# A change to a kernel

A Trainium2 kernel in raw Bass. Each change is traced through the code before it is run; then its result is given, and at the end why.

## The inputs

From the reference program:

~~~python
D_MODEL = 1024
BATCH = 1
SEQ = 256
DEPTH = 1
CHUNK = 64
Q_BLOCK = 128
HEAD_DIM = 64
N_HEADS_SB = 8
N_HEADS_FOX = 8
D_SB = N_HEADS_SB * HEAD_DIM
D_FOX = N_HEADS_FOX * HEAD_DIM
N_BRANCH = 2
IN_SIZES = (D_SB, D_SB, D_SB, D_SB,
            D_FOX, D_FOX, D_FOX, D_FOX,
            N_HEADS_FOX,
            N_BRANCH * D_MODEL)
D_IN = sum(IN_SIZES)
EPS = 1e-6
NEG_BIG = -1e30
D_MIX = D_MODEL
D_ATTN = D_MIX // 2
D_CONV = D_MIX - D_ATTN
N_HEADS = D_ATTN // HEAD_DIM
N_KV = 2
HPG = N_HEADS // N_KV
KV_DIM = N_KV * HEAD_DIM
N_MIX_GROUPS = D_MIX // HEAD_DIM
CONV_WIDTH = 3
CMP_LEN = 32
CMP_STRIDE = 16
CMP_HIDDEN = 256
SLC_LEN = 64
N_SELECT = 16
WINDOW = 512
N_BUCKETS = 32
MAX_DISTANCE = 128
N_GROUPS = 8
EXPERTS_PER_GROUP = 8
N_EXPERTS = N_GROUPS * EXPERTS_PER_GROUP
TOP_K = 2
D_EXPERT = D_MODEL // 2
MOE_BLOCK = 128
FORCED_SCORE = 1e4
N_IN = D_ATTN + 6 * KV_DIM + 3 * N_HEADS + 3 * D_CONV
_drawn_inputs = setup_inputs
def setup_inputs(seed=0):
    out = dict(first_inputs(seed))
    for name, value in second_inputs(seed + 1).items():
        if name != "x":
            out[name + "_2"] = value
    return out
def setup_inputs(seed=0):
    import zlib
    import numpy as np
    out = dict(_drawn_inputs(seed))
    spreads = {}
    factors = {'b_ada': 2.997,
     'norm_g': 5.418,
     'b_gate': 8.0,
     'b_ada_2': 3.965,
     'norm1_w_2': 5.784,
     'q_norm_w_2': 8.0,
     'k_norm_w_2': 8.0,
     'cmp_pos_k_2': 8.0,
     'cmp_pos_v_2': 3.098,
     'out_norm_w_2': 7.397,
     'norm2_w_2': 7.453,
     'b_group_2': 8.0,
     'b_expert_2': 8.0}
    for name, (base, spread) in spreads.items():
        noise = np.random.default_rng([zlib.crc32(name.encode()), seed]).standard_normal(out[name].shape)
        drawn = base * np.exp(spread * noise) if base else spread * noise
        out[name] = jnp.asarray(drawn.astype(out[name].dtype))
    for name, factor in factors.items():
        out[name] = (out[name] * factor).astype(out[name].dtype)
    return out
~~~

## The kernel

This version passes the check below. Parts that the changes do not touch are left out, as marked.

~~~python
from contextlib import ExitStack
import numpy as np
import concourse.bass as bass
from concourse import mybir
ALU = mybir.AluOpType
ACT = mybir.ActivationFunctionType
F32 = mybir.dt.float32
I32 = mybir.dt.int32
AX = mybir.AxisListType.X
P = 128
T = 256
TI = T // P
D = 1024
DC = D // P
HD = 64
H = 8
W5 = 512
EPS = 1e-6
NEG = -1e30
QSCALE = HD ** -0.5
NCMP = (T - 32) // 16 + 1
# ... lines 22 to 25 left out
ROUNDS = MAIN + 2 * T // SLOTS // ITEMS
# ... lines 27 to 29 left out
BROWS = 16
HTV_LAST = 4
FIRST_BANKS = (0, 1, 2, 5)
GROUPS = 3
AHEAD = 2
# ... lines 35 to 42 stand in the diff
def constants():
    p = np.arange(P)[:, None]
    f = np.arange(P)[None, :]
    blocks = [p == f, (p + f >= 0) / 32.0, p >= f, p <= f, p < f, p >= 0 * f, p > f, f + 0 * p,
# ... lines 47 to 53 stand in the diff
    return np.concatenate([np.asarray(b, np.float32) for b in blocks], 1)
def bucket_onehot():
    dist = 255 - np.arange(BM)
    n = np.maximum(dist, 0)
    nf = np.maximum(n, 1).astype(np.float32)
    large = 16 + (np.log(nf / np.float32(16)) / np.float32(np.log(8.0)) * np.float32(16)).astype(np.int32)
    b = np.where(n < 16, n, np.minimum(large, 31))
    b = np.where(dist < 0, 32, b)
    return (np.arange(33)[:, None] == b[None, :]).astype(np.float32)
def build(nc, t, out):
    with ExitStack() as ctx:
        def sb(name, cols, dt=F32, parts=P):
            return ctx.enter_context(nc.sbuf_tensor(name, [parts, cols], dt))
        def sem(name):
            return ctx.enter_context(nc.semaphore(name))
# ... lines 69 to 75 stand in the diff
        x = sb("x_sb", TI * D)
        flex = sb("flex", 4096)
        hT, zS, PT = flex[:, 0:DC * T], flex[:, 2048:2816], flex[:, 2816:3584]
        hoT_all = sb("hoT", BM)
        hoT = hoT_all[0:33, :]
# ... lines 81 to 86 left out
        Pb = sb("Pb", 2 * 384)
        R = sb("R", 384)
        U = sb("U", 2 * 384)
# ... lines 90 to 101 left out
        fl = sb("fl", 6 * 16)
# ... lines 103 to 114 left out
        def cc(o, n=P, parts=P):
            return cst[0:parts, o:o + n]
        IDN = cc(C_ID)
        def ar(o, n):
            return arena[:, o:o + n]
        qT = [ar(0, 1024), ar(2048, 1024)]
        kT = [ar(1024, 1024), ar(3072, 1024)]
        vv = [ar(4096, 1024), ar(5120, 1024)]
# ... lines 123 to 130 stand in the diff
        qkT = ar(6272, 1536)
        kvd = ar(7808, 1024)
        vS = ar(8832, 512)
        X = ar(9344, 1024)
        Hh = ar(10368, 512)
        HE = ar(10880, 512)
        HTk = ar(11392, 64)
        HTv = ar(11456, 512)
        kc = ar(11968, 128)
        kcT = ar(16000, 32)
        Vbd = ar(12112, 512)
        Pc = ar(12624, 512)
        PcT = ar(13136, 512)
        bgt = ar(13648, 1024)
        cu = ar(14672, 1024)
        bR = arena[0:8, 15360:15360 + BM]
        Sc = ar(15696, 256)
        G3 = ar(15952, 48)
        cw0 = ar(4736, 1024)
        cw1 = ar(7808, 1024)
        cw2 = ar(9344, 1024)
        sq = hT
        xe = ar(0, 1024)
        hE = ar(1024, 512)
        hA = ar(1536, 512)
        actT = ar(2048, 512)
        ye = ar(2560, 1024)
        sel, wsel, wc = (U[:, k * 256:(k + 1) * 256] for k in range(3))
        rL = Pb[:, 0:144]
        rE, rO1, rO2, rA = (Pb[:, 144 + k * P:144 + (k + 1) * P] for k in range(4))
        cmpi = Pb[:, 656:736]
# ... lines 162 to 167 left out
        def mslot(q):
# ... lines 169 to 174 left out
            return arena[:, (8192, 12288, 4096)[q - 2]:(8192, 12288, 4096)[q - 2] + 4096]
        def ahead_of(j, e, n):
            homes = [grow[:, 0:W5], grow[:, W5:D], ar(3584, W5), hoT_all[:, 0:W5], cst[:, C_S1:C_S1 + W5], wr[:, 0:W5]]
            homes += [spare[:, k * W5:(k + 1) * W5] for k in range(6)]
            homes += [grow[:, D:D + W5], grow[:, D + W5:2 * D], wrs[:, 0:W5], mod2p[:]]
            return homes[8 * j + 2 * e + n]
# ... lines 181 to 188 stand in the diff
        top_in = [sem(f"top_in{q}") for q in range(2)]
        h0_a, h0_v = sem("h0_a"), sem("h0_v")
        ring_in = [sem(f"ring_in{s}") for s in range(RING)]
        mring_in = [sem(f"mring_in{s}") for s in range(2 * ITEMS)]
        mring_free = sem("mring_free")
        first_in = [sem(f"first_in{j}") for j in range(3)]
        last_in = [sem(f"last_in{j}") for j in range(3)]
        second_free, third_in = sem("second_free"), sem("third_in")
        first_free, t_y, t_ye = sem("first_free"), sem("t_y"), sem("t_ye")
        (ld_id, ld_cst, ld_x, ld_rowsA, ld_rowsB, ld_rows1, ld_small, ld_grow, ld_pool, st_pool, st_out) = [
            sem(n) for n in ("ld_id", "ld_cst", "ld_x", "ld_rowsA", "ld_rowsB", "ld_rows1", "ld_small", "ld_grow",
                             "ld_pool", "st_pool", "st_out")]
        (ms_done, xn_done, xt_done, hta_done, htv_done, ab_done, mod_raw, cols_tr, c1_ok, colB_ok,
         c2_e, c2_ok, ab_ok, ab2_ok) = [
            sem(n) for n in ("ms_done", "xn_done", "xt_done", "hta_done", "htv_done", "ab_done",
                             "mod_raw", "cols_tr", "c1_ok", "colB_ok", "c2_e", "c2_ok", "ab_ok", "ab2_ok")]
        unit_done = [sem("unit_done0"), sem("unit_done1")]
        unit_free = [sem("unit_free0"), sem("unit_free1")]
        (misc_done, misc_free, mod_ok, mod2_sum, tr_done, tr_free, e_sig) = [
            sem(n) for n in ("misc_done", "misc_free", "mod_ok", "mod2_sum", "tr_done", "tr_free", "e_sig")]
        (st_half, st_z, st_zc, st_ln, st_L, st_Lm, st_c, st_w, st_pv) = [
            sem(n) for n in ("st_half", "st_z", "st_zc", "st_ln", "st_L", "st_Lm", "st_c", "st_w", "st_pv")]
        (fx_u, fx_z, fx_m, fx_p, fx_r, fx_fs, fx_sc, fx_pv) = [
            sem(n) for n in ("fx_u", "fx_z", "fx_m", "fx_p", "fx_r", "fx_fs", "fx_sc", "fx_pv")]
        names = ("f_e f_l f_lf ya_ok mg_ok x_ok sq_ok qk_ok cp_T cp_X cp_h cp_e cp_H cp_w2 cp_v cp_k cp_z cp_s "
                 "cp_x cp_p cp_n cv_w cv_w2 rb_ok pad_ok att_ok ld_bg bg_ok").split()
        (f_e, f_l, f_lf, ya_ok, mg_ok, x_ok, sq_ok, qk_ok, cp_T, cp_X, cp_h, cp_e, cp_H, cp_w2, cp_v, cp_k, cp_z,
         cp_s, cp_x, cp_p, cp_n, cv_w, cv_w2, rb_ok, pad_ok, att_ok, ld_bg, bg_ok) = [sem(n) for n in names]
# ... lines 217 to 222 stand in the diff
            sem(n) for n in ("m_sel", "m_wsel", "m_d", "m_xe", "m_e", "m_a", "m_at", "m_atc", "m_ye", "m_cb", "m_cbf",
                             "m_wt", "m_wc", "m_ch")]
        dve_ch, act_ch = sem("dve_chain"), sem("act_chain")
        def colchunk(w, c0, n=W5):
            return w[:, c0:c0 + n].rearrange("(c p) n -> p c n", p=P), (DC, n)
        w_in, w_in2 = t["w_in"][0], t["w_in_2"][0]
        ada, ada2 = t["w_ada"][0], t["w_ada_2"][0]
        ada_home = [ar(8192 * (1 - h), 8192).rearrange("p (c s n) -> p c s n", c=DC, s=2) for h in range(2)]
# ... lines 231 to 238 left out
        for w in (t["w_o_sb"][0], t["w_o_fox"][0]):
            chunks.append((w.rearrange("(c p) n -> p c n", p=P), (4, 1024)))
# ... lines 241 to 245 left out
        for w in (t["cmp_k_w1_2"][0], t["cmp_v_w1_2"][0]):
            chunks.append((w.rearrange("(j p) n -> p j n", p=P), (16, 256)))
# ... lines 248 to 258 left out
            a, b = chunks[n][1]
            return ringv(n)[:, 0:a * b].rearrange("p (a b) -> p a b", a=a)
        def unit_read(u):
            return unit_done[u % 2], u // 2 + 1
# ... lines 263 to 269 stand in the diff
        def rows(ap, c0, n):
            return bass.AP(tensor=ap.tensor, offset=ap.offset + c0, ap=[[0, P], [1, n]])
        def early(tile):
            return tile.rearrange("p (b n) -> p b n", b=2)[:, :, 0:256]
        def late(tile):
            return tile.rearrange("p (b n) -> p b n", b=2)[:, :, 256:384]
        Z_early = ps[:, 2, :].rearrange("p (b n) -> p b n", b=2)
        Z_late = ps[:, 3, 0:256].rearrange("p (b n) -> p b n", b=2)
        def diag(tile):
            return bass.AP(tensor=tile.tensor, offset=tile.offset, ap=[tile.ap[0], [256, 2], [1, P]])
# ... lines 280 to 309 left out
        def zb(buf, b):
            return buf[:, b * 384:(b + 1) * 384]
# ... lines 312 to 315 left out
        JA, JB = PT[:, 0:W5], Pb[:, 0:W5]
        block = ctx.enter_context(nc.Block())
        @block.sync
        def _(sp):
            sp.dma_start(cst[:, 0:2 * P], t["constants"][:, 0:2 * P]).then_inc(ld_id, 16)
# ... lines 321 to 329 left out
            for n in [mod2(0), proj(2), mod2(1)] + list(range(RING + 1, NCH)):
                if n >= RING:
                    sp.wait_ge(*read_by[n - RING])
                sp.dma_start(cview(n), chunks[n][0]).then_inc(ring_in[n % RING], 16)
            w1, w3, w2 = t["w1_2"][0], t["w3_2"][0], t["w2_2"][0]
            def load(half, g, e, expert):
                slots, _ = group_of(half, g)
                q = slots[e]
                w = (w1, w3, w2)[g][bass.ds(expert, 1)] if not isinstance(expert, int) else (w1, w3, w2)[g][expert:expert + 1]
# ... lines 339 to 351 left out
            first = [[read_by[NCH - 4]], [read_by[NCH - 3]], out_of_arena, [], [],
                     [read_by[NCH - 2]], [read_by[NCH - 1]], [(r_lg, 2)]]
            for g in range(2):
                for e in range(ITEMS):
# ... lines 356 to 358 left out
                    if g == 1 and e == 0:
                        sp.wait_ge(st_pool, ST_WR)
# ... lines 361 to 397 left out
            with sp.If(n_over > 0):
                with sp.Fori(PAIRS, ALL_PAIRS) as k:
                    pair(k, [sp.value_load(ids[0:1, bass.ds((k - PAIRS) * (2 * ITEMS) + e, 1)], min_val=0, max_val=NE - 1)
# ... lines 401 to 412 left out
        def _(pe):
            used = [0]
            units = [0]
            misc = [0]
# ... lines 417 to 425 left out
            def misc_bank():
                if misc[0]:
                    pe.wait_ge(misc_free, misc[0])
                misc[0] += 1
# ... lines 430 to 433 left out
            def mod_product(n, bank, done):
                chunk_in(n)
                for c in range(DC):
                    j = c % 4
                    mm = pe.matmul(ps[32 * j:32 * j + 32, bank, :], c32[:, c * 32:(c + 1) * 32], cview(n)[:, c, :],
                                   start=c < 4, stop=c >= 4, skip_group_check=True)
                mm.then_inc(done, 1)
            def keep_clock(n, bank):
                for _ in range(n):
                    pe.matmul(ps[:, bank, 0:256], IDN, cst[:, 0:256], start=True, stop=True)
            def to_features(src3, i, k):
                pe.wait_ge(xn_done, k)
                for c in range(DC):
                    mm = pe.transpose(ps[:, (2, 5)[i] + c // 4, (c % 4) * P:(c % 4 + 1) * P],
                                      src3[:, i, c * P:(c + 1) * P], IDN)
# ... lines 449 to 451 left out
            pe.transpose(ps[:, 7, 0:40], rowsA[0:40, :], cst[0:40, C_ID:C_ID + 40]).then_inc(cols_tr, 1)
            pe.wait_ge(c1_ok, 1)
            def first_modulation(h, k):
                pe.wait_ge(ada_in[h][k], 16)
                for c in (2 * k, 2 * k + 1):
                    for j in range(4):
                        mm = pe.matmul(ps[32 * j:32 * j + 32, 4, 0:256], c32[:, c * 32:(c + 1) * 32],
                                       ada_home[h][:, c, j // 2, (j % 2) * 256:(j % 2 + 1) * 256],
                                       start=c == 0, stop=c == DC - 1, skip_group_check=True)
                if k == 3:
                    mm.then_inc(mod_raw, 1)
            def first_columns(h):
                pe.wait_ge(mod_ok, h + 1)
                for m in range(2):
                    mm = pe.matmul(ps[:, 4, m:8:2], modt[:, m * P:(m + 1) * P], cst[:, C_ID:C_ID + P:32],
                                   start=True, stop=True, skip_group_check=True)
# ... lines 468 to 474 left out
            def first_unit(u, h, between=None):
# ... lines 476 to 481 left out
                for m2 in range(2):
# ... lines 483 to 485 left out
                    for c in range(4 * h, 4 * h + 4):
                        if u == 0 and m2 == 0:
                            first_ready(c)
                        mm = pe.matmul(ps[:, FIRST_BANKS[u], m2 * 256:(m2 + 1) * 256], cview(n)[:, c, o:o + P],
                                       hT3[:, c, :], start=c == 0 and m2 == 0, stop=c == DC - 1, skip_group_check=True)
# ... lines 491 to 508 left out
            pe.transpose(ps[:, 7, 0:116], rowsB[0:116, :], cst[0:116, C_ID:C_ID + 116]).then_inc(cols_tr, 1)
            def stationary_unit(n, half, between=None, moving=hT3, kc_=DC):
                b = unit_bank()
                for m2 in range(2):
                    if between is not None and m2 == 1:
                        between()
                    for c in range(kc_):
                        mm = pe.matmul(ps[:, b, m2 * 256:(m2 + 1) * 256],
                                       cview(n)[:, c, (2 * half + m2) * P:(2 * half + m2 + 1) * P],
                                       moving[:, c, :], start=c == 0, stop=c == kc_ - 1, skip_group_check=True)
                mm.then_inc(unit_done[b], 1)
            def token_unit(lhs3, i, rhs, kc_, n=W5, between=None):
                b = unit_bank()
                for c in range(kc_):
                    if between is not None and c == kc_ // 2:
                        between()
                    mm = pe.matmul(ps[:, b, 0:n], lhs3[:, c, i * P:(i + 1) * P], rhs[:, c, :],
                                   start=c == 0, stop=c == kc_ - 1, skip_group_check=True)
                mm.then_inc(unit_done[b], 1)
            def f_logits(i):
                if i == 0:
                    misc_bank()
                for c in range(DC):
                    mm = pe.matmul(ps[:, 7, i * 8:(i + 1) * 8], hT3[:, c, i * P:(i + 1) * P],
# ... lines 533 to 547 stand in the diff
                pe.wait_ge(mod2_sum, q + 1)
                if q in (4, 5):
                    mm = pe.matmul(ps[:, 7, :], cc(C_ONE), part[:], start=True, stop=True)
                elif 6 <= q < 10:
                    lo = 64 * (q % 2)
                    for c in range(DC):
                        mm = pe.matmul(ps[lo:lo + 64, 7, c:c + 1], part[:, c::DC], cst[:, C_ONE:C_ONE + 1],
                                       start=True, stop=True)
                else:
                    for m in range(4):
                        mm = pe.matmul(ps[:, 7, m:m + 1], part[:, m * P:(m + 1) * P], cst[:, C_ONE:C_ONE + 1],
                                       start=True, stop=True)
                mm.then_inc(misc_done, 1)
            def stick_scores(m):
                if m == 0:
                    pe.wait_ge(ld_cst, 16)
                    pe.wait_ge(unit_free[0], 2)
                    pe.wait_ge(unit_free[1], 2)
                else:
                    pe.wait_ge(st_w, m)
                kw = dict(stop=False, skip_group_check=True)
                for first in range(2):
# ... lines 570 to 572 left out
                    mm = pe.matmul(Z_early[:, b0, :], k0[:, 0:P], q0, start=first == 0, **kw)
                    mm2 = pe.matmul(Z_late[:, b1, :], k1[:, P:T], q1[:, P:T], start=first == 0, **kw)
                    if first == 0:
                        mm.then_inc(st_half, 1)
                        mm2.then_inc(st_half, 1)
                        pe.wait_ge(st_half, 2 * m + 2)
                mm.then_inc(st_z, 1)
                mm2.then_inc(st_z, 1)
# ... lines 581 to 593 stand in the diff
                pe.matmul(ps[:, 6, h * HD:(h + 1) * HD], w[:, blocks[1]:blocks[1] + P], v0, start=start0,
                          stop=False, skip_group_check=True)
                return pe.matmul(ps[:, 6, h * HD:(h + 1) * HD], w[:, blocks[2]:blocks[2] + P], v1, start=False,
                                 stop=False, skip_group_check=True)
            def pair_pv(w, v, m, start):
                o = (m % 2) * 256
                for j in range(2):
                    for b in range(2):
                        h = 2 * m + b
                        mm = pe.matmul(ps[64 * b:64 * b + 64, 5 + m // 2, o + j * P:o + 256], v[:, j, h * HD:(h + 1) * HD],
                                       w[:, b * 384 + j * 256:b * 384 + 256 + j * P], start=start and j == 0, stop=j == 1,
                                       skip_group_check=True)
                return mm
            def stick_pv(m):
# ... lines 608 to 614 stand in the diff
                    pe.wait_ge(unit_free[0], 6)
                    pe.wait_ge(unit_free[1], 6)
                    pe.wait_ge(st_w, 4)
                else:
                    pe.wait_ge(fx_m, 2 * m)
                kw = dict(skip_group_check=True)
                kq = [(kT3[1][64 * b:64 * b + 64, m, :], qT3[1][64 * b:64 * b + 64, m, :]) for b in range(2)]
# ... lines 622 to 628 stand in the diff
                for c in range(3):
                    mm = pe.transpose(ps[:, 4, c * P:(c + 1) * P], zb(Pb, b)[:, c * P:(c + 1) * P], IDN)
                mm.then_inc(tr_done, 1)
            def fox_pv(m):
                if m == 0:
# ... lines 634 to 637 left out
                pair_pv(PT, v3[1], m, m % 2 == 0).then_inc(fx_pv, 1)
# ... lines 639 to 649 left out
            for u in range(3, 26):
# ... lines 651 to 660 left out
                    if q not in (2, 6):
                        stationary_unit(n, half, between)
                    else:
                        token_unit(hT3, half, cview(n), DC, between=between)
                if u == 3:
# ... lines 666 to 673 stand in the diff
                    fox_pv(u // 2 - 8)
                if u in (14, 16, 18, 20):
                    fox_scores(u // 2 - 7)
                if u in (15, 17, 19, 21):
                    fox_transposes(u - 15)
            def gate_row(k):
                misc_bank()
                if k % 2 == 0:
                    mod_product(ADAG + k // 2, 7, misc_done)
                else:
                    pe.matmul(ps[:, 7, :], cc(C_INV), modt[:], start=True, stop=True).then_inc(misc_done, 1)
            def rel_bias(n0, n1):
                misc_bank()
                pe.matmul(ps[0:8, 7, 0:n1 - n0], rbx[0:33, :], hoT[0:33, n0:n1], start=True,
                          stop=True).then_inc(misc_done, 1)
# ... lines 689 to 719 left out
            def qk_transposes(i):
                pe.wait_ge(qk_ok, i + 1)
                for blocks in (range(4), range(4, 6)):
                    tr_bank()
                    for c in blocks:
                        mm = pe.transpose(ps[:, 4, (c % 4) * P:(c % 4 + 1) * P],
                                          QK4[:, i, 2 * c:2 * c + 2, :].rearrange("p h d -> p (h d)"), IDN)
# ... lines 727 to 737 left out
            for kv in range(2):
                for g in range(2):
                    for i in range(TI):
                        mm = pe.transpose(ps[:, 2 + kv, g * 256 + i * P:g * 256 + (i + 1) * P],
                                          kvd6[:, i, kv, g, :, :].rearrange("p a d -> p (a d)"), IDN)
# ... lines 743 to 751 left out
            def attn_scores(w):
                m, a = w // 2, w % 2
                if w:
                    pe.wait_ge(fx_m, 8 + 2 * w)
                qk = [(qkT3[64 * g:64 * g + 64, m, :], qkT3[64 * g:64 * g + 64, 4 + a, :]) for g in range(2)]
                for g, (q, k) in enumerate(qk):
                    pe.matmul(ps[:, 2 + g, 0:P], q[:, 0:P], k[:, 0:P], start=True, stop=False, skip_group_check=True)
                for g, (q, k) in enumerate(qk):
                    pe.matmul(ps[:, 2 + g, P:384], q[:, P:T], k[:, 0:T], start=False, stop=True,
                              skip_group_check=True).then_inc(fx_z, 1)
            attn_tr = {}
            def attn_pv(w, g):
                m, a = w // 2, w % 2
                pe.wait_ge(tr_free, attn_tr[2 * w + g] + 1)
                pv(zb(PT, g), vS4[:, a, 0, g * HD:(g + 1) * HD], vS4[:, a, 1, g * HD:(g + 1) * HD], 4 * g + m,
# ... lines 767 to 770 left out
            def features_shift():
                pe.wait_ge(misc_free, misc[0])
                pe.wait_ge(wsh_ok, 1)
                for c in range(DC):
                    mm = pe.matmul(ps[:, 7, 144:216], cc(C_ONE), wrs[:, c * 72:(c + 1) * 72], start=c == 0,
# ... lines 776 to 779 left out
            for w in range(10):
                if w == 1:
                    pe.wait_ge(cp_X, 4)
                    pe.wait_ge(misc_free, misc[0])
# ... lines 784 to 788 left out
                if w == 7:
                    pe.wait_ge(cv_w, 4)
                    for i in range(TI):
                        b = unit_bank()
                        terms = [(C_S1, 1, i), (C_S2, 0, i)] + ([(C_S1C, 1, 0), (C_S2C, 0, 0)] if i else [])
                        for k, (o, wi, i2) in enumerate(terms):
                            mm = pe.matmul(ps[:, b, :], cc(o), cwp[wi][:, i2, :], start=k == 0,
# ... lines 796 to 826 left out
                if w == 4:
                    pe.wait_ge(cp_k, 1)
                    tr_bank()
                    pe.transpose(ps[:, 4, 0:16], kc[0:16, :], cst[0:16, C_ID:C_ID + 16]).then_inc(tr_done, 1)
                    k_tr = trs[0]
                if w == 5:
                    pe.wait_ge(misc_free, misc[0])
# ... lines 834 to 868 left out
            for n in range(2):
                chunk_in(WO2 + n)
                for c in range(4, DC):
                    pe.matmul(ps[:, banks[n], :], hT3[:, c, 0:P], cview(WO2 + n)[:, c, :], start=c == 4, stop=False,
                              skip_group_check=True)
# ... lines 874 to 877 left out
            for n in range(2):
                for c in range(4):
                    mm = pe.matmul(ps[:, banks[n], :], hT3[:, c, 0:P], cview(WO2 + n)[:, c, :], start=False, stop=c == 3,
                                   skip_group_check=True)
# ... lines 882 to 901 left out
            for c in range(DC):
                if c == 4:
                    pe.wait_ge(ld_pool, LD_WR)
# ... lines 905 to 928 left out
            pe.matmul(ps[:, 7, RK + 64:RK + P], cc(C_LT), A3[:, 1, :], start=False, stop=True).then_inc(r_rk, 1)
# ... lines 930 to 944 left out
            def round_(k, half, first=False, last=False, second=False):
# ... lines 946 to 955 left out
                for g in range(2):
# ... lines 957 to 968 left out
                    for c in range(DC):
# ... lines 970 to 975 left out
                        for e in range(ITEMS):
                            mm = pe.matmul(ps[32 * e:32 * e + 32, g, :], xe3[:, c, 32 * e:32 * e + 32],
                                           mslot(slots[e])[:, c * W5:(c + 1) * W5], start=c == 0, stop=c == DC - 1,
                                           skip_group_check=True)
# ... lines 980 to 984 left out
                for j in range(4):
                    mm = pe.transpose(ps[:, 6, j * P:(j + 1) * P], hA[:, j::4], IDN)
# ... lines 987 to 992 left out
                for j in range(4):
                    if first and j < AHEAD:
                        pe.wait_ge(first_in[j], 16 * 2 * ITEMS)
                    elif j < 3 and (first or last):
                        pe.wait_ge((first_in if first else last_in)[j], 16 * ITEMS)
                    elif j == 3 or j == 0:
                        for q in slots:
                            pe.wait_ge(mring_in[q], landed(k, fill))
                    for n in range(2):
                        for e in range(ITEMS):
                            o = (j - AHEAD if first else j) * D + n * W5
                            w = ahead_of(j, e, n) if first and j < AHEAD else mslot(slots[e])[:, o:o + W5]
                            mm = pe.matmul(ps[32 * e:32 * e + 32, 2 + n, :], actT3[:, j, 32 * e:32 * e + 32], w,
                                           start=j == 0, stop=j == 3, skip_group_check=True)
# ... lines 1007 to 1040 left out
        def _(act):
# ... lines 1042 to 1053 left out
            def to_hT(a, i, k, bank=(2, 5)):
                act.wait_ge(xt_done, k)
                for c in range(4):
# ... lines 1057 to 1059 left out
                    elif a[1] is None:
# ... lines 1061 to 1077 left out
            act.activation(colB[:, 120:128], colB[:, 0:8], ACT.Exp, scale=-1.0).then_inc(c2_e, 1)
            def unit_wait(u):
                act.wait_ge(unit_done[u % 2], u // 2 + 1)
            def unit_copy(u):
# ... lines 1082 to 1086 left out
                elif q in (1, 5):
# ... lines 1088 to 1096 left out
                squares(JA, x3[:, i, n * W5:(n + 1) * W5], D, ssum[:, o:o + 1])
                squares(JB, xn3[:, i, n * W5:(n + 1) * W5], D, ssum[:, o + 1:o + 2])
            def stick_soft(m):
                act.wait_ge(st_zc, m + 1)
                link(act.activation(zS, zS, ACT.Exp))
                act.activation(zS, zS, ACT.Ln, bias=1.0).then_inc(st_ln, 1)
            def stick_weight(m):
                act.wait_ge(st_c, m + 1)
                if m:
                    act.wait_ge(st_pv, m)
                act.activation(early(Pb), Z_early, ACT.Exp)
                act.activation(late(Pb), Z_late, ACT.Exp).then_inc(st_w, 1)
            def soft_exp(k, b, pt_done):
                act.wait_ge(fx_m, k + 1)
                if pt_done is not None:
                    act.wait_ge(tr_done, pt_done)
                z, p = zb(zS, b), zb(Pb, b)
                act.activation(p[:, 0:P], z[:, 0:P], ACT.Exp, bias=MX[:, 16 + 2 * b:17 + 2 * b],
                               accum_out=SM[:, sm(k):sm(k) + 1])
                act.activation(p[:, P:384], z[:, P:384], ACT.Exp, bias=MX[:, 17 + 2 * b:18 + 2 * b],
# ... lines 1117 to 1120 left out
            def p_copy(b, pv_need):
# ... lines 1122 to 1124 left out
                act.copy(zb(PT, b), ps[:, 4, 0:384]).then_inc(tr_free, 1)
                trs[0] += 1
            def soft_scale(k):
                act.wait_ge(fx_r, k + 1)
                p = zb(Pb, k % 2)
# ... lines 1130 to 1132 left out
            for u in range(26):
# ... lines 1134 to 1138 left out
                if u < 24:
# ... lines 1140 to 1142 left out
                    elif q in (3, 7):
                        unit_wait(u)
                        act.activation(sz3[q // 4][:, u % 2, :], ps[:, u % 2, :], ACT.Exp, scale=-1.0).then_inc(e_sig, 1)
                    else:
# ... lines 1147 to 1149 left out
                        for m2 in range(2):
                            c = 2 * (u - 16) + m2
                            ins = act.activation(gate(u - 16)[:, m2 * 256:(m2 + 1) * 256],
                                                 ps[:, u % 2, m2 * 256:(m2 + 1) * 256], ACT.Exp, scale=-1.0,
                                                 bias=bgn[:, c:c + 1])
                        ins.then_inc(unit_free[u % 2], 1)
                if u == 3:
                    act.wait_ge(f_e, 1)
                    link(act.activation(fl[:, 32:48], fl[:, 32:48], ACT.Exp))
                    act.activation(fl[:, 32:48], fl[:, 32:48], ACT.Ln, bias=1.0).then_inc(f_l, 1)
# ... lines 1160 to 1177 left out
            for i in range(TI):
                for k in range(3):
# ... lines 1180 to 1192 left out
                    elif k == 1:
                        act.copy(vS4[:, 1, i, :], src[:, 128:256])
                        act.copy(QK4[:, i, 10:12, :], src[:, 0:128].rearrange("p (h d) -> p h d", h=2))
                        act.activation(G3[:, i * 24:(i + 1) * 24], src[:, 256:280], ACT.Exp, scale=-1.0) \
# ... lines 1197 to 1230 left out
            for w in range(10):
# ... lines 1232 to 1243 left out
                if w == 1:
                    act.wait_ge(cp_h, 1)
                    act.activation(HE[0:64, 0:256], ps[0:64, 7, 0:256], ACT.Exp, scale=-1.0).then_inc(cp_e, 1)
# ... lines 1247 to 1265 left out
                if w == 5:
                    act.wait_ge(cp_s, 1)
                    act.activation(Pc4[:, :, :, 0:16], Sc4, ACT.Exp).then_inc(cp_x, 1)
# ... lines 1269 to 1296 left out
            for i in range(TI):
                for n in range(2):
                    act.wait_ge(x_ok, 4 + 2 * i + n + 1)
                    act.wait_ge(ms_done, n_ms[0])
                    squares(U[:, 0:W5], x3[:, i, n * W5:(n + 1) * W5], D, ssum[:, 12 + 2 * i + n:13 + 2 * i + n])
                    if i == n == 1:
                        x_columns(1, 1, 2)
                    elif i == 1:
# ... lines 1305 to 1307 left out
                    elif n == 1:
                        x_columns(0, 0)
            normed(1)
            for i in range(TI):
                act.wait_ge(r_s, i + 1)
                act.activation(rG[:, 8 * i:8 * i + 8], rG[:, 8 * i:8 * i + 8], ACT.Exp)
                act.activation(rt[:, 8 + i:9 + i], rt[:, 6 + i:7 + i], ACT.Exp).then_inc(r_e, 1)
            def round_(it):
# ... lines 1316 to 1322 left out
                act.activation(hE, ps[:, 0, :], ACT.Exp, scale=-1.0).then_inc(m_e, 1)
# ... lines 1324 to 1333 left out
        def _(dve):
# ... lines 1335 to 1339 left out
            def bc(ap, n):
                return bass.AP(tensor=ap.tensor, offset=ap.offset, ap=list(ap.ap) + [[0, n]])
# ... lines 1342 to 1355 left out
            def to_hT(a, i, k, bank=(3, 6)):
                dve.wait_ge(xt_done, k)
                for c in range(4, DC):
# ... lines 1359 to 1361 left out
                    elif a[1] is None:
# ... lines 1363 to 1373 left out
            def first_features(h):
# ... lines 1375 to 1384 left out
                for c in range(o, o + 4):
                    dve.tensor_scalar(hT3[:, c, P:T], ps[:, 5 + h, (c % 4) * P:(c % 4 + 1) * P], ab[:, c:c + 1],
# ... lines 1387 to 1403 left out
            def stick_split(m):
# ... lines 1405 to 1407 left out
                dve.tensor_scalar(early(zS), Z_early, 40.0, None, ALU.min)
                dve.tensor_scalar(late(zS), Z_late, 40.0, None, ALU.min).then_inc(st_zc, 1)
                dve.tensor_scalar(early(U[:]), Z_early, 40.0, -40.0, ALU.max, ALU.add)
                link(dve.tensor_scalar(late(U[:]), Z_late, 40.0, -40.0, ALU.max, ALU.add))
            def stick_log(m):
                dve.wait_ge(st_ln, m + 1)
                if m:
                    dve.wait_ge(st_c, m)
                dve.scalar_tensor_tensor(PT, zS, -1.0, U[:], ALU.mult, ALU.subtract).then_inc(st_L, 1)
            def row_max(k, b, bias0, bias1):
                dve.wait_ge(fx_z, k + 1)
                if k >= 2:
                    dve.wait_ge(fx_p, k - 1)
                z = zb(zS, b)
                dve.tensor_tensor_reduce(z[:, 0:P], ps[:, 2 + b, 0:P], bias0, 1.0, -3e38, ALU.add, ALU.max,
                                         MX[:, 2 * b:2 * b + 1])
                link(dve.tensor_tensor_reduce(z[:, P:384], ps[:, 2 + b, P:384], bias1, 1.0, -3e38, ALU.add, ALU.max,
                                              MX[:, 2 * b + 1:2 * b + 2]))
                dve.tensor_scalar(MX[:, 16 + 2 * b:18 + 2 * b], MX[:, 2 * b:2 * b + 2], -1.0, None, ALU.mult) \
                    .then_inc(fx_m, 1)
            def gate_raw():
                dve.wait_ge(misc_done, misc[0] + 1)
                dve.tensor_copy(modt[:], ps[:, 7, :]).then_inc(misc_free, 1)
                misc[0] += 1
            def mod_row(o):
                dve.wait_ge(misc_done, misc[0] + 1)
                dve.tensor_tensor(grow[:, o:o + W5], grow[:, o:o + W5], ps[:, 7, :], ALU.add).then_inc(misc_free, 1)
                misc[0] += 1
# ... lines 1436 to 1451 left out
            misc = [0]
            dve.wait_ge(c2_ok, 1)
            for u in range(26):
                q = u // 2
                if u == 3:
                    dve.wait_ge(misc_done, 1)
                    dve.wait_ge(ld_small, 16 * 11)
                    f2 = fl[:, 0:16].rearrange("p (i h) -> p i h", i=2)
                    b2 = bass.AP(tensor=bfr[:].tensor, offset=bfr[:].offset, ap=[bfr[:].ap[0], [0, 2], [1, 8]])
                    dve.tensor_tensor(f2, ps[:, 7, 0:16].rearrange("p (i h) -> p i h", i=2), b2,
                                      ALU.add).then_inc(misc_free, 1)
                    misc[0] += 1
                    dve.wait_ge(misc_free, 1)
                    link(dve.tensor_scalar(fl[:, 16:32], fl[:, 0:16], -1.0, None, ALU.mult))
                    dve.tensor_tensor(fl[:, 32:48], fl[:, 0:16], fl[:, 16:32], ALU.min).then_inc(f_e, 1)
                    dve.wait_ge(f_l, 1)
                    dve.scalar_tensor_tensor(fl[:, 48:64], fl[:, 16:32], 0.0, fl[:, 32:48], ALU.max,
                                             ALU.add).then_inc(f_lf, 1)
# ... lines 1470 to 1472 left out
                if u % 2 == 1 and 5 <= u < 5 + 2 * MODQ:
# ... lines 1474 to 1478 left out
                    elif k >= 6:
                        lo, o = 64 * (k % 2), DC * ((k - 6) // 2)
                        dve.wait_ge(misc_done, misc[0] + 1)
                        dve.tensor_tensor(mod2c[lo:lo + 64, 24 + o:32 + o], ps[lo:lo + 64, 7, 0:DC],
                                          pcol[lo:lo + 64, o:o + DC], ALU.add).then_inc(misc_free, 1)
                        misc[0] += 1
                    else:
                        dve.wait_ge(misc_done, misc[0] + 1)
# ... lines 1487 to 1502 stand in the diff
                        dve.reciprocal(CO[:, 2 * k:2 * k + 2], SM[:, 2 * k:2 * k + 2]).then_inc(fx_r, 1)
                if u in (6, 7, 14, 15):
                    s = sz3[q // 4][:, u % 2, :]
                    dve.wait_ge(e_sig, (u - 5) if u < 8 else (u - 11))
# ... lines 1507 to 1534 left out
            for b in range(2):
                for j in range(4):
# ... lines 1537 to 1543 left out
                    if u in (28, 29):
                        lo, n_ = (0, W5) if u == 28 else (W5, BM - W5)
                        dve.wait_ge(misc_done, misc[0] + 1)
                        dve.tensor_copy(bR[:, lo:lo + n_], ps[0:8, 7, 0:n_]).then_inc(misc_free, 1)
                        misc[0] += 1
# ... lines 1549 to 1608 left out
            for kv in range(2):
                for a in range(2):
# ... lines 1611 to 1613 left out
                    t_in = bass.AP(tensor=src.tensor, offset=src.offset + a, ap=[pstep, [2, 16], [256, 2], [16, NCMP]])
                    pos = colB[lo:lo + 64, 80 + 16 * kv:96 + 16 * kv]
                    p_in = bass.AP(tensor=pos.tensor, offset=pos.offset, ap=[pos.ap[0], [1, 16], [0, 2], [0, NCMP]])
# ... lines 1617 to 1620 left out
            dve.wait_ge(ld_pool, LD_BIAS)
            for w in range(10):
# ... lines 1623 to 1627 left out
                if w < 8:
                    m, a = w // 2, w % 2
                    for g in range(2):
                        row_max(8 + 2 * w + g, g, B[:, 4 * g + m, P:256], B[:, 4 * g + m, 0:256])
# ... lines 1632 to 1684 left out
            for half in (1, 0):
# ... lines 1686 to 1690 left out
                for i in range(TI):
                    dst = xn3[:, i, half * W5:(half + 1) * W5].rearrange("p (h d) -> p h d", d=HD)
                    src = dst if half else ps[:, 5 + i, :].rearrange("p (h d) -> p h d", d=HD)
                    dve.tensor_tensor(dst, src, bc(r[:, i * H:(i + 1) * H], HD), ALU.mult).then_inc(xn_done, 1)
# ... lines 1695 to 1770 left out
            dve.tensor_copy(hT3[:, 6:8, P:T], ps[:, 3, 256:512].rearrange("p (c t) -> p c t", c=2)).then_inc(hx_v, 1)
# ... lines 1772 to 1835 left out
            def round_(it, first=False, last=False, further=None):
# ... lines 1837 to 1870 left out
                elif not last:
# ... lines 1872 to 1923 left out
        def _(pool):
# ... lines 1925 to 1949 left out
            pool.dma_start(cst[:, 2 * P:], t["constants"][:, 2 * P:]).then_inc(ld_cst, 16)
            pool.memset(rbx[:], NEG).then_inc(rb_ok, 1)
# ... lines 1952 to 1959 left out
            def below_diagonal(tile):
                return pool.affine_select(out=diag(tile), in_=diag(tile), compare_op=ALU.is_gt, fill=0.0, base=0,
                                          pattern=[[0, 2], [1, P]], channel_multiplier=-1)
            for m in range(H // 2):
# ... lines 1964 to 1985 stand in the diff
            pool.wait_ge(x_ok, 1)
            for q in range(0, P, BROWS):
                pool.dma_start(B[q:q + BROWS], bass.AP(tensor=bias_dram.tensor, offset=P - 1 - q,
                                                       ap=[[H * BM - 1, BROWS], [BM, H], [1, BW]])).then_inc(ld_pool, 16)
# ... lines 1990 to 1994 left out
            def over_72(col):
                return bass.AP(tensor=col.tensor, offset=col.offset, ap=[col.ap[0], [1, DC], [0, 72]])
# ... lines 1997 to 2000 left out
            pool.dma_start(wr_dram.rearrange("(p c) n -> p (c n)", p=P), wr[:]).then_inc(st_pool, 16)
            pool.wait_ge(ld_pool, LD_BIAS)
            for k in range(3):
                pool.dma_start(cw[:, k * W5:(k + 1) * W5], rows(t["conv_w_2"], k * W5, W5)).then_inc(ld_pool, 16)
            pool.wait_ge(ld_pool, LD_CW)
# ... lines 2006 to 2010 left out
            pool.wait_ge(st_pool, ST_WR)
            pool.wait_ge(wsum_done, 1)
            pool.dma_start(wrs3, wr_dram.rearrange("(c p) n -> p c n", p=P)).then_inc(ld_pool, 16)
# ... lines 2014 to 2017 left out
def kernel(**inputs):
# ... lines 2019 to 2024 left out
    arrays["b_gate_columns"] = _np.ascontiguousarray(arrays.pop("b_gate").reshape(2 * DC, P).T)
# ... lines 2026 to 2028 left out
    t = {n: nc.dram_tensor(f"in_{n}_dram", a.shape, F32, kind="ExternalInput").ap() for n, a in arrays.items()}
    out = nc.dram_tensor("out_0_dram", (1, T, D), F32, kind="ExternalOutput").ap()
# ... lines 2031 to 2033 left out
~~~

## The check

Each version is built for the chip and then run in the instruction-level simulator with its race detector on. The run must end, and the outputs must be finite and agree with the reference within bounds. A version can fail by a data race, a semaphore race, a deadlock, NaN or inf, wrong values, a read of memory that it has not written, or a refusal by the build. The simulator fills memory that was never written with NaN and refuses most reads of bytes that still belong to an earlier tile.

## Change 1, to the kernel above

~~~diff
--- before.py
+++ after.py
@@ -35,8 +35,7 @@
 PAIRS, ALL_PAIRS = MAIN // 2, ROUNDS // 2
 C_ID, C_INV, C_GE, C_LE, C_LT, C_ONE, C_GT, C_IOTA, C_S1, C_S1C, C_S2, C_S2C = [k * P for k in range(12)]
 C_NM = 12 * P
-C_NS = C_NM + 256
-C_D64 = C_NS + P
+C_D64 = C_NM + 256
 C_D8 = C_D64 + 64
 C_THR = C_D8 + 8
 C_N = C_THR + 8
@@ -47,7 +46,6 @@
               f == p + 1, (p == 127) & (f == 0), f == p + 2, f == p - 126]
     f2 = np.arange(256)[None, :]
     blocks.append(np.where(128 + p - f2 >= 0, 0.0, NEG))
-    blocks.append(np.where(p >= f, NEG, 0.0))
     blocks.append(np.tile(64.0 - np.arange(64), (P, 1)))
     blocks.append(np.tile(8.0 - np.arange(8), (P, 1)))
     blocks.append(np.tile(np.append(32.0 * np.arange(1, 8), 1e9), (P, 1)))
@@ -69,7 +67,6 @@
         ps = ctx.enter_context(nc.psum_tensor("ps", [P, 8, W5], F32))
         bias_dram = nc.dram_tensor("bias_dram", [BROWS, H, BM], F32).ap()
         wr_dram = nc.dram_tensor("wr_dram", [D, 72], F32).ap()
-        f_dram = nc.dram_tensor("f_dram", [H, 2 * P], F32).ap()
         ring = sb("ring", RING * 4096)
         arena = sb("arena", 16384)
         cst = sb("cst", C_N)
@@ -123,8 +120,6 @@
         sz = [ar(6144, 1024), ar(7168, 1024)]
         gates = ar(8192, 4096)
         fg = ar(14336, 1024)
-        FB = ar(12288, H * 2 * P)
-        F8 = arena[0:8, 15360:15360 + 2 * P]
         B = ar(0, H * BW).rearrange("p (h f) -> p h f", h=H)
         cw = ar(3200, 1536)
         QK = ar(4736, 1536)
@@ -181,8 +176,8 @@
         def group_of(half, g):
             n = GROUPS * half + g
             return [4 * (n % 2) + e for e in range(ITEMS)], n // 2
-        ST_BIAS, ST_WR = (16 * n for n in (2, 3))
-        LD_BIAS, LD_CW, LD_WR = (16 * n for n in (9, 12, 13))
+        ST_BIAS, ST_WR = (16 * n for n in (1, 2))
+        LD_BIAS, LD_CW, LD_WR = (16 * n for n in (8, 11, 12))
         def landed(k, fill):
             return k * (16 * GROUPS) + 16 * (fill + 1)
         ada_in = [[sem(f"ada_in{h}{k}") for k in range(4)] for h in range(2)]
@@ -217,6 +212,7 @@
         (r_lg, r_s, r_e, r_A, r_rk, r_nb, r_st, r_ci, r_it, ids_ok, r_rn, r_xn) = [
             sem(n) for n in ("r_lg", "r_s", "r_e", "r_A", "r_rk", "r_nb", "r_st", "r_ci", "r_it", "ids_ok", "r_rn", "r_xn")]
         gr_sum = sem("gr_sum")
+        st_wm = sem("st_wm")
         wsh_ok, wsc_ok, wsum_done = [sem(n) for n in ("wsh_ok", "wsc_ok", "wsum_done")]
         hx_a, hx_v, o_ch, m_xa, m_xv = [sem(n) for n in ("hx_a", "hx_v", "o_ch", "m_xa", "m_xv")]
         (m_sel, m_wsel, m_d, m_xe, m_e, m_a, m_at, m_atc, m_ye, m_cb, m_cbf, m_wt, m_wc, m_ch) = [
@@ -263,7 +259,7 @@
         read_by = []
         for q in range(12):
             read_by += [unit_read(2 * q + 1)] + ([(mod2_sum, q + 1)] if q < MODQ else [])
-        read_by += [(misc_done, 13), (misc_done, 15), unit_read(27), unit_read(31), unit_read(34), unit_read(35),
+        read_by += [(misc_done, 12), (misc_done, 14), unit_read(27), unit_read(31), unit_read(34), unit_read(35),
                     unit_read(39), unit_read(40), unit_read(41), (cp_h, 1), (cp_h, 1),
                     unit_read(43), (mod2_sum, 11), unit_read(45), (mod2_sum, 12), unit_read(47), unit_read(52), unit_read(53)]
         assert len(read_by) == NCH
@@ -533,15 +529,6 @@
                                    wf[:, c * 8:(c + 1) * 8], start=c == 0, stop=c == DC - 1)
                 if i:
                     mm.then_inc(misc_done, 1)
-            def forget_sums():
-                misc_bank()
-                pe.wait_ge(ld_cst, 16)
-                pe.wait_ge(f_lf, 1)
-                le, one = cc(C_LE), C_ONE - C_LE
-                sums = bass.AP(tensor=le.tensor, offset=le.offset, ap=[le.ap[0], [one, 2], [1, P]])
-                pe.matmul(ps[0:8, 7, 0:2 * P], fl[:, 48:56], sums, start=True, stop=False, skip_group_check=True)
-                pe.matmul(ps[0:8, 7, P:2 * P], fl[:, 56:64], le, start=False, stop=True,
-                          skip_group_check=True).then_inc(misc_done, 1)
             def mod2_out(q):
                 misc_bank()
                 part = mod2b[q % 2]
@@ -581,13 +568,9 @@
             def stick_after(m):
                 pe.wait_ge(st_Lm, 2 * m + 2)
                 kw = dict(start=False, skip_group_check=True)
-                never = cc(C_NS)
-                never2 = bass.AP(tensor=never.tensor, offset=never.offset, ap=[never.ap[0], [0, 2], [1, P]])
                 pe.matmul(Z_early, cc(C_GE), early(PT), stop=False, **kw)
-                pe.matmul(Z_late, cc(C_GE), late(PT), stop=False, **kw)
                 pe.matmul(Z_early[:, :, P:256], cc(C_ONE), late(PT), stop=True, **kw)
-                pe.matmul(Z_early[:, :, 0:P], IDN, never2, stop=True, **kw)
-                pe.matmul(Z_late, IDN, never2, stop=True, **kw).then_inc(st_c, 1)
+                pe.matmul(Z_late, cc(C_GE), late(PT), stop=True, **kw).then_inc(st_c, 1)
             def pv(w, v0, v1, h, blocks, start0):
                 pe.matmul(ps[:, 5, h * HD:(h + 1) * HD], w[:, blocks[0]:blocks[0] + P], v0, start=start0,
                           stop=False, skip_group_check=True)
@@ -608,7 +591,7 @@
                 if m == 0:
                     pe.wait_ge(unit_free[0], 3)
                     pe.wait_ge(unit_free[1], 3)
-                pe.wait_ge(st_w, m + 1)
+                pe.wait_ge(st_wm, 2 * m + 2)
                 pair_pv(Pb, v3[0], m, m % 2 == 0).then_inc(st_pv, 1)
             def fox_scores(m):
                 if m == 0:
@@ -622,7 +605,14 @@
                 for b, (k, q) in enumerate(kq):
                     pe.matmul(ps[:, 2 + b, 0:P], q[:, 0:P], k[:, 0:P], start=True, stop=False, **kw)
                 for b, (k, q) in enumerate(kq):
-                    pe.matmul(ps[:, 2 + b, P:384], q[:, P:T], k[:, 0:T], start=False, stop=True, **kw).then_inc(fx_z, 1)
+                    pe.matmul(ps[:, 2 + b, P:384], q[:, P:T], k[:, 0:T], start=False, stop=False, **kw)
+                for b in range(2):
+                    pe.wait_ge(fx_u, 2 * m + b + 1)
+                    u = zb(U, b)
+                    twice = bass.AP(tensor=u.tensor, offset=u.offset, ap=[u.ap[0], [0, 2], [1, P]])
+                    pe.matmul(ps[:, 2 + b, 0:256], cc(C_ONE), twice, start=False, stop=True, **kw)
+                    pe.matmul(ps[:, 2 + b, 256:384], cc(C_ONE), u[:, P:256], start=False, stop=False, **kw)
+                    pe.matmul(ps[:, 2 + b, 256:384], cc(C_ONE), u[:, 256:384], start=False, stop=True, **kw).then_inc(fx_z, 1)
             def p_transposes(k, b, ready):
                 tr_bank()
                 pe.wait_ge(ready, k + 1)
@@ -666,8 +656,6 @@
                     f_logits(1)
                 if u % 2 == 1 and 5 <= u < 5 + 2 * MODQ:
                     mod2_out(u // 2 - 2)
-                if u == 7:
-                    forget_sums()
                 if u in (4, 6, 8, 10):
                     stick_scores(u // 2 - 2)
                 if u in (16, 18, 20, 22):
@@ -1487,16 +1475,11 @@
                         dve.tensor_tensor(mod2c[:, 4 * k:4 * k + 4], ps[:, 7, 0:4], colB[:, 8 + 4 * k:12 + 4 * k],
                                           ALU.add).then_inc(misc_free, 1)
                         misc[0] += 1
-                if u == 7:
-                    dve.wait_ge(misc_done, misc[0] + 1)
-                    dve.tensor_copy(F8, ps[0:8, 7, 0:2 * P]).then_inc(misc_free, 1)
-                    misc[0] += 1
                 if u in (4, 6, 8, 10):
                     stick_split(u // 2 - 2)
                 if u in (14, 16, 18, 20):
                     for b in range(2):
-                        dve.wait_ge(fx_u, u - 13 + b)
-                        row_max(u - 14 + b, b, zb(U, b)[:, 0:P], zb(U, b)[:, P:384])
+                        row_max(u - 14 + b, b, cst[:, C_NM + P:C_NM + 256], cst[:, C_NM:C_NM + 256])
                     mod2_part((u - 1) // 2, (u - 1) % 2)
                     for k in (u - 14, u - 13):
                         dve.wait_ge(fx_p, k + 1)
@@ -1964,22 +1947,19 @@
                 pool.wait_ge(st_L, m + 1)
                 for b in range(2):
                     below_diagonal(zb(PT, b)).then_inc(st_Lm, 1)
-                if m == 1:
-                    pool.wait_ge(misc_free, 4)
-                    pool.dma_start(f_dram, F8).then_inc(st_pool, 16)
-                elif m == 2:
-                    pool.wait_ge(st_pool, 16)
-                    pool.dma_start(FB, bass.AP(tensor=f_dram.tensor, offset=f_dram.offset,
-                                               ap=[[0, P], [1, H * 2 * P]])).then_inc(ld_pool, 16)
-            pool.wait_ge(ld_pool, 16)
+                pool.wait_ge(st_w, m + 1)
+                for b in range(2):
+                    below_diagonal(zb(Pb, b)).then_inc(st_wm, 1)
+            pool.wait_ge(f_lf, 1)
             pool.wait_ge(ld_cst, 16)
             for h in range(H):
                 if h >= 2:
-                    pool.wait_ge(fx_m, h - 1)
-                u, f = zb(U, h % 2), FB[:, h * 2 * P:(h + 1) * 2 * P]
-                pool.tensor_tensor(u[:, 0:P], f[:, 0:P], cst[:, C_NM + P:C_NM + 2 * P], ALU.add)
-                pool.tensor_tensor(u[:, P:384], f, cst[:, C_NM:C_NM + 2 * P], ALU.add).then_inc(fx_u, 1)
-            pool.wait_ge(misc_free, 18)
+                    pool.wait_ge(fx_z, h - 1)
+                u = zb(U, h % 2)
+                pool.tensor_scalar(u[:, 0:P], cc(C_LE), fl[:, 48 + h:49 + h], None, ALU.mult)
+                pool.tensor_scalar(u[:, P:256], cc(C_ONE), fl[:, 48 + h:49 + h], None, ALU.mult)
+                pool.tensor_scalar(u[:, 256:384], cc(C_LE), fl[:, 56 + h:57 + h], None, ALU.mult).then_inc(fx_u, 1)
+            pool.wait_ge(misc_free, 17)
             pool.dma_start(bias_dram.rearrange("q h m -> h q m"),
                            bass.AP(tensor=bR.tensor, offset=bR.offset, ap=[bR.ap[0], [0, BROWS], [1, BM]])).then_inc(st_pool, 16)
             pool.wait_ge(st_pool, ST_BIAS)
~~~

### Trace

1. Hunks in order.
 - Constants: the `C_NS` block goes; `C_D64`, `C_D8`, `C_THR` and `C_N` drop by 128.
 - `f_dram`, `FB` and `F8` go.
 - `ST_BIAS, ST_WR` become 16 and 32; `LD_BIAS, LD_CW, LD_WR` become 128, 176 and 192. Semaphore `st_wm` is new.
 - `read_by` has 13 and 15 become 12 and 14.
 - `forget_sums` goes, with its call, the DVE copy and its `misc_free` increment.
 - `stick_after` loses the `never` matmuls (banks 2, 3).
 - `stick_pv` waits on `st_wm`.
 - `fox_scores` adds three matmuls per head into bank 2+b, with `fx_u` waits.
 - `row_max` takes masks from `cst`.
 - Pool masks `Pb`, fills `U` from `fl`, and waits for 17 instead of 18 on `misc_free`.

2. Constants. The removed array block sits between the 256-column block and the 64-column block, exactly where `C_NS` stood. Names and data move together. `ahead_of` uses `cst[:, C_S1:C_S1 + W5]`, columns 1024 to 1535, which lie before `C_NM` = 1536. No printed line still uses `C_NS`, and the tensor shrinks.

3. Are the `misc` counts right? Old order: logits 1, `mod2_out(0)` 2 at u=5, `mod2_out(1)` 3 at u=7, the forget sums 4, which matches the removed `misc_free, 4`. If `MODQ` is 10 (its line is left out; branches run to `q < 10`), the old total is 12. `gate_row(0)` then gives 13 and `gate_row(2)` 15, which agrees with the old `read_by`. After `gate_row(3)` = 16, the two `rel_bias` calls give 17 and 18, the old Pool wait. Taking one away yields 12, 14, 17, as written. PE and DVE lose one each at the same u, so the relative counts stay paired.

4. DMA counts. `st_pool` had f, bias, wr as 16, 32, 48; without f they are 16 and 32. `ld_pool` had FB 16, then 128/`BROWS` = 8 loads to 144, three `cw` to 192, `wrs` to 208. It now reaches 128, 176, 192. All match the new constants, and readers use the names.

5. Does removing `never` leave masked weights in `Pb`? `never` added NEG where p >= f, in the early block 0:P and in the late block. `diag(tile)` covers offsets 0 and 256 of each 384-column half, which are those same two blocks. `affine_select` keeps f - p > 0 and fills 0 elsewhere. The kept set is p < f, the complement of the removed mask, so the weights agree.

6. The remaining three matmuls: `Z_early` gets GE times early, its second half gets ONE times late, and `Z_late` gets GE times late. All use start=False, as before. The last one increments `st_c`; the Trainium skill's TensorE page states that matmuls complete in program order, so `st_c` covers the earlier two. The first half of `Z_early` never gets stop=True. The PSUM page says `last_mm` has no observable effect, and `skip_group_check=True` is given.

7. Can the unmasked exponent overflow? In a masked position all later PT rows of that column are zero too, so ACT evaluates exp of the raw score. The input is clamped at 40 only for the softplus path. A raw score above about 88 would write inf into `Pb`. The select replaces it with the fill before PE reads, so no inf enters the product. Whether scores reach that size is not decided by the printed lines; it remains a small exposure to a check on intermediate values.

8. Order of `Pb`, m=0: ACT increments `st_w` on the late exp, after the early exp on the same queue. Pool waits `st_w` 1, masks b=0 and b=1, `st_wm` reaches 2, and PE waits `2 * m + 2` = 2. For m=1, ACT waits `st_pv` 1 before rewriting `Pb`, and that follows PE's wait. At m=3 the count is 8. Pool's wait for `st_w` m+1 needs `st_c`, which needs `st_Lm` 2m+2, issued just before it: no cycle.

9. `U` ownership. Stick code writes `U` on DVE and reads it in `stick_log`. Pool starts filling after `st_w` 4, which follows `st_c`, `st_Lm` and `st_L` of m=3, so DVE's reads are finished. For h=2 Pool waits `fx_z` 1, set by the last of head 0's matmuls that read `U`; for h=7 it waits 6, set by head 5. PE at m=0 waits `fx_u` 1 and 2, at m=3 it waits 7 and 8. Heads 0 and 1 need no `fx_z`, so the alternation starts. `fl[:, 48:64]` is covered by `f_lf`. Three Pool instructions carry one increment on the last; each core finishes its own share in turn, so the count covers all three.

10. Values. LE[p,j] is p <= j, so ones-transposed times LE·fl gives the cumulative sum at key j on every query row. Columns 0:128 and 128:256 take the first token block's sum through `twice`. Columns 256:384 take the first block's total from `u[:, P:256]` plus the second block's cumulative sum. That equals the old `sums` row, and `48 + h` and `56 + h` select the right block of `fl`. The mask `C_NM + P` is p >= f for the first 128 columns and `C_NM` serves the 256 later ones, as Pool added before.

11. PSUM for banks 2 and 3: the first matmul of each bank has start=True and clears its bits; columns P:384 then overwrite and set them, and the ones products add everywhere. Next m, PE waits `fx_m` 2m, after DVE's reads.

12. Do K=64 scores and K=128 sums collide in a bank? Scores of b use rows 64b and write bank 2+b only. The following full-height matmul occupies every row group, including those of the score before it, so it is not a disjoint row tile. The page warns of different row tiles only; an overlap check stricter than this is a remaining risk.

13. DVE now reads `cst` mask columns without its own `ld_cst` wait. PE waited `ld_cst` in `stick_scores(0)`, and `fx_z` carries that to DVE. PE's removed wait in `forget_sums` came later than this one. `row_max` has one PSUM input and one SBUF input; Pool touches only SBUF.

14. Weighing: counts, masks, buffer reuse and sums all close. The riskiest new access is PE's read of `Pb` after in-place masking, closed by `pe.wait_ge(st_wm, 2 * m + 2)`. The exponent range in step 7 and the row tiles in step 12 are the leftovers. The forecast is a pass.

Verdict before the run: it passes the check (chance of passing: 76 in 100).

### Result

The version produced NaN or inf.

~~~text
NonfiniteError: dt.float32@ps_set+1024:[[4096, 128], [1, 512]]_acted has 212 nonfinite elements, 0.323486328125%
~~~

## Trying a fix

Step 7 found it. Offset 1024 with 512 columns is bank 2, `Z_early`; `_acted` is the exponential in `stick_weight`, nonfinite in 212 of 65536 elements. A repair must bound the exponent before `ACT.Exp`, for `Z_late` too; a later select is too late.

~~~diff
--- before.py
+++ after.py
@@ -1093,6 +1093,7 @@
                 if m:
                     act.wait_ge(st_pv, m)
-                act.activation(early(Pb), Z_early, ACT.Exp)
-                act.activation(late(Pb), Z_late, ACT.Exp).then_inc(st_w, 1)
+                act.activation(early(Pb), Z_early, ACT.Relu, scale=-1.0)
+                link(act.activation(late(Pb), Z_late, ACT.Relu, scale=-1.0))
+                act.activation(Pb[:], Pb[:], ACT.Exp, scale=-1.0).then_inc(st_w, 1)
             def soft_exp(k, b, pt_done):
                 act.wait_ge(fx_m, k + 1)
~~~

The exponential now sees min(Z, 0), so no weight exceeds 1. Kept weights have exponents at or below zero apart from rounding, and Pool still zeroes the masked ones. `early` and `late` together cover all 768 columns of `Pb`, and `link` orders the in-place read as in `stick_soft`. `st_w` still follows both PSUM reads. The remaining risks are `link`, whose body is left out, and a second fault in the untested forget-gate sums. Chance of passing: 84 in 100.

The patched version passed the check.

The pass confirms the overflow diagnosis, and the patched version was not run on a chip. The patch removes the inf itself: `ACT.Exp` now sees min(Z, 0), in the early and the late blocks alike. Pool zeroes the masked values with or without the bound, and in the kept ones the bound only cuts rounding above zero, so apart from rounding the weights that PE reads are unchanged. The masking in Pool and the rest of the change stay. The price is a third activation in `stick_weight` and a `link` between `ACT.Relu` and `ACT.Exp`. The three lines were tested only together.

## Why change 1 failed

A nonfinite result of an activation ends the run under this check, even where a later instruction would overwrite it. Before the change, `pe.matmul(Z_early[:, :, 0:P], IDN, never2, stop=True, **kw)` and its `Z_late` twin put NEG on the p >= f positions ahead of the exponential. Where f > p, the sums keep the exponent at or below zero apart from rounding.

On a chip (not run), `below_diagonal(zb(Pb, b))` selects by position with fill 0.0 before PE reads, so likely only the checker objects.

The trace in hindsight. Step 7 found the place and misjudged its weight. Its sentence that the select replaces the inf before PE reads holds, but it called what remains "a small exposure to a check on intermediate values". It left open whether raw scores reach 88 and gave little weight to that check, although, as the result shows, NaN or inf on the way also fails a version.

The printed code pointed the other way. `stick_split` builds softplus from `ALU.min` at 40 and `ALU.max` at 40 followed by an add of -40, a split that changes anything only if scores can exceed 40. The inputs scale `norm_g` by 5.418 and `b_ada` by 2.997. The largest score was not computed, but no printed line bounds it.

Step 5 compared only the masked weights, not the values that Exp sees. Step 14 ranked the ordering of `Pb` above this and forecast a pass. The patched version keeps that ordering and passes. The counts in steps 4, 8 and 9 hold on recount.

To carry over. When a mask moves from before an exponential to after it, and the check stops on nonfinite intermediates, the exponent must be bounded at the masked positions too; where nothing printed bounds it, count an inf on the way among the leading risks, even if a later select discards it.
